# A change to a kernel

A Trainium2 kernel in Tile. Each change is traced through the code before it is run; then its result is given, and at the end why.

## The inputs

From the reference program:

~~~python
D_MODEL = 1024
BATCH = 1
SEQ = 256
DEPTH = 2
GRID_W = 64
CTX_LEN = 256
CHUNK = 64
CONV_K = 7
EPS = 1e-6
F32 = jnp.float32
M_HEADS = 16
M_HEAD_DIM = 64
M_INNER = M_HEADS * M_HEAD_DIM
M_GROUPS = 2
M_STATE = 128
M_CONV_DIM = M_INNER + 2 * M_GROUPS * M_STATE
M_IN = M_INNER + M_CONV_DIM + 2 * M_HEADS
R_HEADS = 16
R_HEAD_DIM = 64
R_W = R_HEADS * R_HEAD_DIM
R_DECAY_LORA = 64
R_AAA_LORA = 64
R_GATE_LORA = 160
R_IN = 3 * R_W + 2 * R_DECAY_LORA + 2 * R_AAA_LORA + R_GATE_LORA
R_GN_EPS = 64e-5
G_HEADS = 8
G_HEAD_DIM = 128
G_W = G_HEADS * G_HEAD_DIM
G_IN = 4 * G_W + 4 * G_HEADS
R_OFF = M_IN
G_OFF = R_OFF + R_IN
GATE_OFF = G_OFF + G_IN
N_IN = GATE_OFF + 3 * D_MODEL
D_FF = 4 * D_MODEL
kernel_name = 'hybrid_ssd_rwkv7_gdn_prefix_dit'
_first_inputs = setup_inputs
_narrow_inputs = setup_inputs
~~~

The reference program's inputs, by name, type and shape:

~~~text
x: float32 [1, 256, 1024]
c: float32 [1, 1024]
ctx: float32 [1, 256, 1024]
c_ctx: float32 [1024]
ada_w: float32 [2, 1024, 6144]
ada_b: float32 [2, 6144]
norm1_g: float32 [2, 1024]
norm2_g: float32 [2, 1024]
final_g: float32 [1024]
w_in: float32 [2, 1024, 13280]
m_conv_w: float32 [2, 7, 1536]
m_conv_b: float32 [2, 1536]
m_a_log: float32 [2, 2, 16]
m_dt_bias: float32 [2, 2, 16]
m_d: float32 [2, 16]
m_norm_g: float32 [2, 1024]
r_mu: float32 [2, 3488]
r_w0: float32 [2, 2, 1024]
r_w2: float32 [2, 2, 64, 1024]
r_a0: float32 [2, 2, 1024]
r_a2: float32 [2, 2, 64, 1024]
r_g2: float32 [2, 160, 1024]
r_k_k: float32 [2, 1024]
r_k_a: float32 [2, 1024]
r_r_k: float32 [2, 16, 64]
r_ln_g: float32 [2, 1024]
r_ln_b: float32 [2, 1024]
g_conv_w: float32 [2, 7, 3072]
g_a_log: float32 [2, 2, 8]
g_dt_bias: float32 [2, 2, 8]
g_norm_g: float32 [2, 128]
w_bm: float32 [2, 1024, 1024]
w_br: float32 [2, 1024, 1024]
w_bg: float32 [2, 1024, 1024]
w_out: float32 [2, 1024, 1024]
w_ff1: float32 [2, 1024, 4096]
w_ff2: float32 [2, 4096, 1024]
~~~

## The kernel

This version passes the check below. Parts that the changes do not touch are left out, as marked.

~~~python
import math
from contextlib import ExitStack
import concourse.bass as bass
import concourse.tile as tile
from concourse import mybir
from concourse.masks import make_identity
F32 = mybir.dt.float32
F32R = mybir.dt.float32r
AF = mybir.ActivationFunctionType
ALU = mybir.AluOpType
AX = mybir.AxisListType
D = 1024
T = 512
NL = 2
# ... lines 15 to 17 left out
GATE_OFF = 10208
# ... lines 19 to 21 left out
def weave(*parts):
    live = [[g, n, 0] for g, n in parts]
    while live:
        p = min(live, key=lambda e: (e[2] + 0.5) / e[1])
        p[2] += 1
        try:
            next(p[0])
        except StopIteration:
            live.remove(p)
            continue
        yield
def drain(g):
    for _ in g:
        pass
class Hybrid:
    def __init__(self, tc, ins, out, dbg=None):
        self.tc, self.nc, self.ins, self.out, self.dbg = tc, tc.nc, ins, out, dbg
# ... lines 39 to 41 left out
    def pool(self, name, bufs=1, space=None):
# ... lines 43 to 46 left out
    def act(self, out, in_, func, bias=0.0, scale=1.0, **kw):
        return self.nc.scalar.activation(out, in_, func, bias=bias, scale=scale, **kw)
    def tt(self, out, a, b, op=ALU.mult, eng=None):
        return (eng or self.nc.vector).tensor_tensor(out=out, in0=a, in1=b, op=op)
    def ts(self, out, a, s1, op0=ALU.mult, s2=None, op1=None, eng=None):
        e = eng or self.nc.vector
        if op1 is None:
            return e.tensor_scalar(out=out, in0=a, scalar1=s1, scalar2=None, op0=op0)
        return e.tensor_scalar(out=out, in0=a, scalar1=s1, scalar2=s2, op0=op0, op1=op1)
    def stt(self, out, a, s, b, op0=ALU.mult, op1=ALU.mult):
        return self.nc.vector.scalar_tensor_tensor(out=out, in0=a, scalar=s, in1=b, op0=op0, op1=op1)
    def mm(self, out, lhsT, rhs, start=True, stop=True, **kw):
        return self.nc.tensor.matmul(out, lhsT, rhs, start=start, stop=stop, **kw)
    def tr(self, out, in_):
        p = in_.shape[0]
        return self.nc.tensor.transpose(out, in_, self.ident[:p, :p])
    def dma(self, out, in_):
        return self.nc.sync.dma_start(out=out, in_=in_)
    def load(self, out, in_):
        return self.nc.sync.dma_start(out=out, in_=in_)
    def gen(self, shape=None, name="gen"):
        return self.ps.tile(shape or [128, 512], F32, tag="gen", name=name)
    def ggen(self, shape, name):
        return self.sp.tile(shape, F32, tag="ggen", name=name, bufs=1)
    def mmt(self, name="mm"):
        return self.mp.tile([128, T], F32, tag="mm", name=name)
# ... lines 73 to 77 left out
        self.tt(out, in_, e, ALU.pow, eng=self.nc.gpsimd)
    def consts(self, sp):
        nc, cp = self.nc, self.cp
        self.ident = cp.tile([128, 128], F32, name="ident")
# ... lines 82 to 85 left out
        gp = nc.gpsimd
# ... lines 87 to 91 left out
        self.mmask = cp.tile([128, 64], F32, name="mmask")
# ... lines 93 to 123 left out
        rows = sp.tile([128, 128], F32, name="crows")
        I = self.ins
        for li in range(NL):
# ... lines 127 to 129 left out
        ps = self.gen([128, 128], "bps")
# ... lines 131 to 136 left out
    def wblock(self, src, n=128, eng=None):
# ... lines 138 to 140 left out
            raw = self.wp.tile([128, kk, n], F32, tag="wraw", name="wraw", bufs=self.raw_bufs)
# ... lines 142 to 145 left out
    def split(self, pool, raw, shape, tag, eng=None):
# ... lines 147 to 149 left out
        self.tt(lo, raw, hi.bitcast(F32), ALU.subtract, eng=eng)
        return hi, lo
    def gemm(self, ps, w, a, t0=0, t1=T, m=128):
        ahi, alo = a
        n = 0
        for k, (whi, wlo) in enumerate(w):
# ... lines 156 to 158 left out
    def proj(self, li, col, m=128, t0=0, eng=None):
        w = self.wblock(self.ins["w_in"][li][:, col : col + m], m, eng)
        ps = self.mmt("pj")
        self.gemm(ps[0:m, t0:], w, self.h, t0, T, m)
        return ps
    def cond(self, p):
# ... lines 165 to 167 left out
        rows = p.tile([16, 128], F32, name="crw")
# ... lines 169 to 173 left out
        self.act(t, raw, AF.Tanh, scale=0.5)
# ... lines 175 to 178 left out
    def ada(self, li, blocks, pool):
# ... lines 180 to 183 left out
        for b in blocks:
# ... lines 185 to 192 left out
            S = pool.tile([128, 128], F32, tag="adaS", name="adaS", bufs=2)
# ... lines 194 to 200 left out
    def token_rms(self, x, pool, t0, n=1.0 / D):
        nc = self.nc
        acc = self.gen(name="nacc")
        for k in range(8):
            sq = pool.tile([128, T], F32, tag="nsq", name="nsq", bufs=3)
# ... lines 206 to 224 left out
    def norm_h(self, li, which, x, pool, t0=0, perm=False, rb=None):
# ... lines 226 to 229 left out
        B = mt[:, 3 * which]
        hhi = self.hp.tile([128, 8, T], F32R, tag="hhi", name="hhi")
        hlo = self.hp.tile([128, 8, T], F32R, tag="hlo", name="hlo")
        if rb is None:
            rb = self.token_rms(x, pool, t0)
        for k in range(8):
            t = pool.tile([128, T], F32, tag="nt", name="nt", bufs=3)
            for m, a in ((1, 0), (0, 256)):
# ... lines 238 to 241 left out
                src, hi, lo = t[:, sl], hhi[:, k, sl], hlo[:, k, sl]
                if perm and m == 0:
                    src = src.rearrange("p (r c) -> p c r", r=4)
# ... lines 245 to 249 left out
    def params(self, li, pp):
        nc, I = self.nc, self.ins
        pt = self.lp.tile([128, 4, 128], F32, name="ptab")
        rows = pp.tile([128, 4, 128], F32, name="prows")
        nc.gpsimd.memset(rows, 0.0)
        self.pc = {}
# ... lines 256 to 278 left out
        ps = self.gen(name="pps")
# ... lines 280 to 295 left out
    def scalars(self, li, sp):
        nc, I = self.nc, self.ins
# ... lines 298 to 301 left out
        with nc.allow_non_contiguous_dma(reason="a few columns"):
# ... lines 303 to 311 left out
        ps = self.mmt("sps")
# ... lines 313 to 328 left out
        self.act(e, e, AF.Exp, scale=-1.0)
# ... lines 330 to 365 left out
        last = sp.tile([64, 8], F32, name="slast")
# ... lines 367 to 384 left out
        for R, tk in ((R1, self.tokA), (R2, self.tokB)):
# ... lines 386 to 393 left out
        self.csM = lp.tile([128, 8, 16], F32, name="csM")
        self.dtM = lp.tile([128, 8, 16], F32, name="dtM")
        self.wM = lp.tile([128, 8, 16], F32, name="wM")
        for R, tk in ((cs[0:64], self.csM), (dt, self.dtM), (el, self.wM)):
            pt = self.gen(name="spm")
            for c in range(8):
                dup = sp.tile([64, 2, 64], F32, tag="sdup", name="sdup", bufs=2)
# ... lines 401 to 409 left out
    def shift_mix(self, ps, ti, out, m=128, t0=0):
        nc = self.nc
        s0 = t0 // 256
        u = self.rp.tile([128, 2, 258], F32, tag="smu", name="smu")
# ... lines 414 to 416 left out
        if isinstance(out, list):
            parts = [(out[s], ps[0:m, 256 * s : 256 * s + 256], u[0:m, s, 0:256]) for s in range(s0, 2)]
        else:
            o = out[0:m, t0:].rearrange("p (s t) -> p s t", s=2 - s0)
            parts = [(o, ps[0:m, t0:].rearrange("p (s t) -> p s t", s=2 - s0), u[0:m, s0:, 0:256])]
# ... lines 422 to 427 left out
    def rwkv_lora(self, li, gp):
        nc, I = self.nc, self.ins
        f = lambda ap: ap.bitcast(F32)
        a, b = slice(0, 64), slice(64, 128)
        LS = []
        gt = lambda: gp.tile([128, T], F32, tag="gt", name="gt")
        for i in range(2):
# ... lines 435 to 439 left out
            S = gp.tile([128, 2, T], F32R, tag=f"LS{i}", name="LS")
# ... lines 441 to 446 left out
        for hp in range(8):
# ... lines 448 to 463 left out
    def rwkv_gates(self, li, gp):
        nc, I = self.nc, self.ins
        t0 = 256 if li == NL - 1 else 0
# ... lines 467 to 522 left out
    def rwkv_proj(self, li, hp):
        nc, I, rp = self.nc, self.ins, self.rp
        last = li == NL - 1
        R = {}
        tiles = lambda tag: [rp.tile([128, 256], F32, tag=tag, name=tag, bufs=3) for _ in range(2)]
        for nm, i in (("k", 1), ("v", 2), ("r", 0)):
# ... lines 529 to 533 left out
            if nm == "k":
                R["kkn"] = kx = tiles("kkn")
                ps = self.gen([128, 4, 2], "kss")
                for q in range(2):
                    sq = rp.tile([128, 256], F32, tag="t3", name="ksq")
# ... lines 539 to 557 left out
    def rwkv_prep(self, li, hp, q):
        nc, rp = self.nc, self.rp
        skip = q == 0 and li == NL - 1
        cs_ = slice(128 * hp, 128 * hp + 128)
        sl = slice(256 * q, 256 * q + 256)
        ta = rp.tile([128, 2, 256], F32, tag="ta", name="ta")
# ... lines 564 to 567 left out
        S = {}
        cs = rp.tile([128, 2, 256], F32, tag="rcs", name="rcs")
# ... lines 570 to 581 left out
        PP = rp.tile([128, 2, 8, 33], F32, tag="PP", name="PP")
# ... lines 583 to 588 left out
        self.act(PI, PP, AF.Exp, scale=HALF_W)
        self.act(PP, PP, AF.Exp, scale=-HALF_W)
# ... lines 591 to 596 left out
        S.update(W=W, PC=PC)
        for e in range(2):
            p = slice(64 * e, 64 * e + 64)
            eng = nc.gpsimd if e else None
# ... lines 601 to 641 left out
        if not skip:
# ... lines 643 to 645 left out
            pb = self.gen([128, 256], "bon")
# ... lines 647 to 666 left out
    def rwkv_inv(self, S, q, U):
# ... lines 668 to 679 left out
        XT = rp.tile([128, 8, 32], F32, tag="XT", name="XT", bufs=2)
# ... lines 681 to 685 left out
    def rwkv_scan(self, li, hp, q, S, Unext):
        nc, rp = self.nc, self.rp
        skip = q == 0 and li == NL - 1
        U, W, KT, XT, PC = S["U"], S["W"], S["KT"], S["XT"], S["PC"]
        sl = slice(256 * q, 256 * q + 256)
        A = [self.sp.tile([128, 512], F32, tag="sc", name=f"rA{d}") for d in range(2)]
        for s in range(8):
            cc = (s, 7 - s)
            for d in range(2):
# ... lines 695 to 699 left out
                Z = rp.tile([128, 64], F32, tag="Z", name="Z", bufs=2)
# ... lines 701 to 736 left out
        gT = rp.tile([128, 256], F32, tag="gT", name="gT")
# ... lines 738 to 744 left out
        self.ts(st[:, 0], st[:, 0], 1.0 / 64)
        self.tt(y, y, st[:, 0].unsqueeze(2).to_broadcast([128, 4, 64]), ALU.subtract)
        ys = rp.tile([128, 4, 64], F32, tag="ryT", name="rys")
        self.act(ys, y, AF.Square)
        nc.vector.tensor_reduce(out=st[:, 1], in_=ys, axis=AX.X, op=ALU.add)
        self.ts(st[:, 1], st[:, 1], 1.0 / 64, ALU.mult, 64e-5, ALU.add)
        self.rsqrt(st[:, 2], st[:, 1], 4)
        self.tt(y, y, st[:, 2].unsqueeze(2).to_broadcast([128, 4, 64]))
        yield
        py = self.gen([128, 256], "ryT")
        for j in range(2):
            self.tr(py[:, 128 * j : 128 * j + 128], yf[:, 128 * j : 128 * j + 128])
        yT = rp.tile([128, 256], F32, tag="ryT", name="ryT")
        self.act(yT, py, AF.Identity, bias=self.pc["r_ln_b"][:, hp : hp + 1], scale=self.pc["r_ln_g"][:, hp : hp + 1])
        self.tt(yT, yT, S["bT"], ALU.add, eng=nc.gpsimd)
        self.tt(yT, yT, gT, eng=nc.gpsimd)
        self.dma(self.yD[li][1][128 * hp : 128 * hp + 128, sl], yT)
        yield
    def rwkv_chain(self, li):
        units = [(hp, q) for hp in range(8) for q in range(2)]
        n = len(units)
# ... lines 766 to 770 left out
        yield from self.rwkv_proj(li, 0)
        for i in range(n + 2):
            parts = []
            if 1 <= i <= n:
                hp, q = units[i - 1]
                inv = self.rwkv_inv(St[i - 1], q, Us[q])
                next(inv)
            if i >= 2:
                hp, q = units[i - 2]
                parts.append((self.rwkv_scan(li, hp, q, St[i - 2], Us[1]), self.N_RS))
            if 1 <= i <= n:
                parts.append((inv, self.N_RI))
            if i < n:
                hp, q = units[i]
                parts.append((self.rwkv_prep(li, hp, q), self.N_RA))
                if q == 1 and hp < 7:
                    parts.append((self.rwkv_proj(li, hp + 1), self.N_RP))
            yield from weave(*parts)
            if i < n:
                St[i] = self.S1
    def conv(self, ps, w, b, out, pool, t0=0):
        nc, n_act = self.nc, self.n_act
        s0 = t0 // 256
        ns = 2 - s0
        x = pool.tile([128, 2, 262], F32, tag="cin", name="cin")
        nc.gpsimd.memset(x[:, s0:, 0:3], 0.0)
        nc.gpsimd.memset(x[:, s0:, 259:262], 0.0)
        nc.scalar.copy(x[:, s0:, 3:259], ps[:, t0:].rearrange("p (s t) -> p s t", s=ns))
        xs = lambda k: x[:, s0:, k : k + 256]
        pa = None
        for i in range(n_act):
            pi = pool.tile([128, 2, 256], F32, tag="cpr", name="cpr", bufs=2)
            if i or b is None:
                self.act(pi[:, s0:], xs(6 - i), AF.Copy, scale=w(6 - i))
            else:
                self.act(pi[:, s0:], xs(6 - i), AF.Identity, bias=b, scale=w(6 - i))
            if i:
                self.tt(pa, pa, pi[:, s0:], ALU.add, eng=nc.gpsimd)
            else:
                pa = pi[:, s0:]
        acc = pa
        for k in range(0, 7 - n_act):
            self.stt(acc, xs(k), w(k), acc, ALU.mult, ALU.add)
        self.act(xs(0), acc, AF.Tanh)
        self.stt(out[:, t0:].rearrange("p (s t) -> p s t", s=ns), xs(0), 1.0, acc, ALU.add, ALU.mult)
    def zsilu(self, li, col, out, t0, pool):
        ps = self.proj(li, col, 128, t0)
        t = pool.tile([128, T], F32, tag="cpr", name="zt", bufs=2)
        self.act(t[:, t0:], ps[:, t0:], AF.Tanh, scale=0.5)
        self.stt(out[:, t0:], t[:, t0:], 1.0, ps[:, t0:], ALU.add, ALU.mult)
    def gdn_conv(self, li, ti, dst, a=0):
        ps = self.proj(li, G_OFF + 128 * ti, 128, a)
        yield
        self.conv(ps, lambda k: self.gconv_col(k, ti), None, dst, self.gp, a)
        yield
    def gdn_ss(self, x, a, tag, bufs=1):
        gp = self.gp
        ps = self.ggen([128, 4], "gss")
        sq = gp.tile([128, T], F32, tag="gsq", name="gsq")
        self.act(sq[:, a:], x[:, a:], AF.Square)
        for j in range(a // 128, 4):
            self.mm(ps[:, j : j + 1], sq[:, 128 * j : 128 * j + 128], self.ones[:, 0:1])
        se = gp.tile([128, 4], F32, tag=tag, name=tag, bufs=bufs)
        self.ts(se[:, a // 128 :], ps[:, a // 128 :], EPS, ALU.add)
        return se
    N_GA = 24
    def gdn_prep(self, li, h):
        nc, gp = self.nc, self.gp
        t0 = 256 if li == NL - 1 else 0
        j0 = t0 // 128
        KQ = gp.tile([128, 2, T], F32, tag="KQ", name="KQ", bufs=2)
# ... lines 842 to 844 left out
        bb = lambda ap, n: ap.unsqueeze(2).to_broadcast([128, ap.shape[1], n])
        E = gp.tile([128, 2, 4, 64], F32, tag="gE", name="gE", bufs=2)
        E2 = gp.tile([128, 4, 64], F32, tag="gE2", name="gE2")
        for hf in range(2):
            src = self.csG[li][hf, 16 + h : 64 : 32].rearrange("d t l -> d (t l)").unsqueeze(0).to_broadcast([64, 2, 256])
            self.load(E[64 * hf : 64 * hf + 64].rearrange("p d t l -> p d (t l)"), src)
        yield from self.gdn_conv(li, 8 + h, KQ[:, 0])
        for d in range(2):
            ct = bb(self.tokA[:, :, row(d)], 64)
            if d == 1:
                self.tt(E2, E[:, d], ct, ALU.max)
                self.tt(E2, ct, E2, ALU.subtract)
            self.tt(E[:, d], E[:, d], ct, ALU.min)
            self.tt(E[:, d], E[:, d], ct, ALU.subtract)
        self.act(E, E, AF.Exp)
        self.act(E2, E2, AF.Exp)
# ... lines 861 to 869 left out
        self.ts(ncc, cc, -1.0)
        yield
        pg = self.ggen([128, 4, 64], "ggr")
        for c in range(8):
            o = slice(64 * (c % 2), 64 * (c % 2) + 64)
            kc = KQ[:, 0, 64 * c : 64 * c + 64]
            self.mm(pg[o, c // 2], kc, kc)
        Mt = gp.tile([128, 2, 4, 64], F32, tag="gMt", name="gMt")
        for d in range(2):
            self.tt(Mt[:, d], pg, E2 if d else E[:, 0])
# ... lines 880 to 889 left out
        def rest():
            yield from self.gdn_conv(li, h, KQ[:, 1], t0)
            sq = self.gdn_ss(KQ[:, 1], t0, "gsk")
            self.rsqrt(qs[:, j0:], sq[:, j0:], 4 - j0)
            self.ts(qs[:, j0:], qs[:, j0:], 128.0**-0.5)
            for d in range(2):
                ed = E[:, d, j0:]
                self.tt(ed, ed, self.gmask[:, d].unsqueeze(1).to_broadcast([128, 4 - j0, 64]), eng=nc.gpsimd)
            yield
            pg = self.ggen([128, 4, 64], "ggr")
            for c in range(t0 // 64, 8):
                o = slice(64 * (c % 2), 64 * (c % 2) + 64)
# ... lines 902 to 915 left out
        XT = self.gXT[h % 2]
# ... lines 917 to 946 left out
    N_GB = 4
    def gdn_prep2(self, li, h):
        nc, gp = self.nc, self.gp
        t0 = 256 if li == NL - 1 else 0
        KQ, V = self.G
# ... lines 952 to 959 left out
        KE = gp.tile([128, 2, 4, 128], F32, tag="gKE", name="gKE")
# ... lines 961 to 965 left out
        self.Gs.update(nv=nv, KE=KE, KQ=KQ)
        yield
    N_GS = 8
    def gdn_scan(self, li, h, S_):
        nc, gp = self.nc, self.gp
        last = li == NL - 1
        t0 = 256 if last else 0
        nv, KE, E, KQ, XT, cc, qs = (S_[n] for n in ("nv", "KE", "E", "KQ", "XT", "cc", "qs"))
        S = gp.tile([128, 2, 128], F32, tag="gS", name="gS")
        nc.gpsimd.memset(S, 0.0)
        F = [self.sp.tile([128, 4, 128], F32, tag="gsc", name=f"gF{d}") for d in range(2)]
        osb = gp.tile([128, 4, 128], F32, tag="gos", name="gos")
        for q in range(2):
            skip = q == 0 and last
            for s in range(4):
                R = gp.tile([128, 128], F32, tag="gR", name="gR")
                VP = gp.tile([128, 128], F32, tag="gVP", name="gVP", bufs=2)
                for d in range(2):
                    c = 4 * q + (s if d == 0 else 3 - s)
                    t, hf = c // 2, c % 2
                    o, cl = slice(64 * hf, 64 * hf + 64), slice(64 * c, 64 * c + 64)
# ... lines 987 to 989 left out
                    self.mm(f[o, 0], KQ[:, 0, cl], S[:, d])
                    if not skip:
                        self.mm(f[o, 1], KQ[:, 1, cl], S[:, d])
                    nec = self.necs[o, d, t, h : h + 1]
                    self.stt(R[o], f[o, 0], nec, nv[o, t], ALU.mult, ALU.add)
                    self.mm(f[o, 0], XT[o, 4 * d + t], R[o])
                    if d == 0:
                        self.act(VP[o], f[o, 0], AF.Copy, scale=cc[o, 0, t : t + 1])
                    else:
                        nc.scalar.copy(VP[o], f[o, 0])
                    if not skip:
                        self.mm(f[o, 3], E[o, d, t], VP[o])
                    if not (q == 1 and s == 3):
                        self.mm(f[:, 2], KE[o, d, t], VP[o])
                        e0 = self.ELB[:, r_, c : c + 1]
                        self.stt(S[:, d], S[:, d], e0, f[:, 2], ALU.mult, ALU.add)
                    if not skip:
                        if s < 2:
                            self.act(osb[o, t], f[o, 1], AF.Copy, scale=ec)
# ... lines 1009 to 1013 left out
    N_GF = 4
    def gdn_finish(self, li, h):
        nc, gp = self.nc, self.gp
        t0 = 256 if li == NL - 1 else 0
        osb, qs = self.Go
        zs = gp.tile([128, T], F32, tag="gzs", name="gzs")
# ... lines 1020 to 1023 left out
        sq = gp.tile([128, 4, 128], F32, tag="gsq", name="gosq")
        self.act(sq[:, j0:], ob, AF.Square)
        st = gp.tile([128, 3, 4], F32, tag="gst", name="gst")
        a, b, c = (st[:, i, j0:] for i in range(3))
        nc.vector.tensor_reduce(out=a, in_=sq[:, j0:], axis=AX.X, op=ALU.add)
# ... lines 1029 to 1031 left out
        self.ts(a, a, EPS, ALU.add)
        self.rsqrt(c, a, n)
        self.tt(c, c, qv)
        yield
        self.tt(ob, ob, c.unsqueeze(2).to_broadcast([128, n, 128]))
        yield
        py = self.ggen([128, 4, 128], "gyT")
        for t in range(j0, 4):
            self.tr(py[:, t], osb[:, t])
        yT = gp.tile([128, T], F32, tag="gsq", name="gyT")
# ... lines 1042 to 1061 stand in the diff
        for X in self.gXT:
            self.nc.gpsimd.memset(X, 0.0)
        for h in range(9):
            scan = self.gdn_scan(li, h - 1, self.Gs) if h else None
            if h == 0:
                yield from self.gdn_prep(li, 0)
            elif h < 8:
                yield from weave((scan, self.N_GS), (self.gdn_prep(li, h), self.N_GA))
# ... lines 1070 to 1152 stand in the diff
                        self.tt(v8(o), v8(P[d]), self.tokB[:, 2 * q + c // 2, r0 : r0 + 8].unsqueeze(2).to_broadcast([128, 8, 64]))
                        offs.append((c // 2, o))
                if not (q == 1 and s == 3):
                    pst = self.sp.tile([128, 512], F32, tag="sc", name="mst")
                    self.mm(pst, Bt[64 * d : 64 * d + 64, c], xw[64 * d : 64 * d + 64, c])
                    el = self.ELB[:, 32 * d + 8 * g : 32 * d + 8 * g + 8, 4 * q + c].unsqueeze(2).to_broadcast([128, 8, 64])
# ... lines 1159 to 1192 stand in the diff
            self.ts(yt, yt, ss[:, 1:2], ALU.mult, 0.5, ALU.mult)
            yield
# ... lines 1195 to 1210 stand in the diff
            nc.scalar.copy(yhi[:, k, t0:], y[:, t0:])
            self.tt(ylo[:, k, t0:], y[:, t0:], yhi[:, k, t0:].bitcast(F32), ALU.subtract)
            if k % 4 == 3:
                yield
        for n in range(8):
            tg = bp.tile([128, T], F32, tag="tg", name="tg", bufs=2)
            c = 1024 * m + 128 * n
            self.load(tg[:, t0:], self.tD[li][c : c + 128, t0:])
            w = self.wblock(I[wn][li][:, 128 * n : 128 * n + 128], 128, eng())
            ps = self.mmt("yp")
            self.gemm(ps[:, t0:], w, (yhi, ylo), t0, T)
            dst = mixed[:, n, t0:] if first else tg[:, t0:]
            self.stt(dst, tg[:, t0:], 1.0, ps[:, t0:], ALU.add, ALU.mult)
            if not first:
                self.tt(mixed[:, n, t0:], mixed[:, n, t0:], tg[:, t0:], ALU.add)
            yield
    N_G = 10
    def residual(self, li, which, x, n, ps, t0):
        for m, a in ((1, 0), (0, 256)):
            if a >= t0:
                g = self.modT[:, li, 16 + 24 * which + n, m : m + 1]
                xs = x[:, n, a : a + 256]
                self.stt(xs, ps[:, a : a + 256], g, xs, ALU.mult, ALU.add)
# ... lines 1234 to 1241 stand in the diff
                    continue
                src, hi, lo = (z[:, k, a : a + 256] for z in (mixed, mhi, mlo))
                if li % 2 == 1 and a:
                    src = src.rearrange("p (c r) -> p r c", r=4)
                    hi, lo = (z.rearrange("p (r c) -> p r c", r=4) for z in (hi, lo))
                nc.scalar.mul(hi, src, 0.5)
                self.stt(lo, src, 0.5, hi.bitcast(F32), ALU.mult, ALU.subtract)
        yield
        for n in range(8):
            w = self.wblock(I["w_out"][li][:, 128 * n : 128 * n + 128], 128, eng())
            ps = self.mmt("op")
            self.gemm(ps[:, t0:], w, (mhi, mlo), t0, T)
            self.residual(li, 0, x, n, ps, t0)
            yield
    def mlp(self, li, x, mp, eng):
        nc, I = self.nc, self.ins
        t0 = 256 if li == NL - 1 else 0
        h = self.norm_h(li, 1, x, mp, t0)
        yield
        for g in range(4):
            fhi, flo = [], []
            for n in range(8):
                w = self.wblock(I["w_ff1"][li][:, 1024 * g + 128 * n : 1024 * g + 128 * n + 128], 128, eng())
# ... lines 1265 to 1271 left out
                nc.scalar.copy(fh[:, t0:], r[:, t0:])
                self.tt(fl[:, t0:], r[:, t0:], fh[:, t0:].bitcast(F32), ALU.subtract)
                fhi.append(fh)
                flo.append(fl)
                yield
            for n in range(8):
                w = self.wblock(I["w_ff2"][li][1024 * g : 1024 * g + 1024, 128 * n : 128 * n + 128], 128, eng())
                ps = self.mmt("f2")
                i = 0
                for k, (whi, wlo) in enumerate(w):
                    for a, b in ((whi, fhi), (whi, flo), (wlo, fhi)):
                        self.mm(ps[:, t0:], a, b[k][:, t0:], start=(i == 0), stop=(i == 23))
# ... lines 1284 to 1287 left out
    def load_x(self, pool):
# ... lines 1289 to 1291 left out
        self.dma(raw[:, 0:2], self.ins["ctx"][0].rearrange("(j p) d -> p j d", p=128))
        self.dma(raw[:, 2:4], self.ins["x"][0].rearrange("(j p) d -> p j d", p=128))
        yield
        for k in range(8):
            ps = self.gen(name="xT")
            for j in range(4):
                self.tr(ps[:, 128 * j : 128 * j + 128], raw[:, j, 128 * k : 128 * k + 128])
            nc.vector.tensor_copy(x[:, k], ps)
        self.x = x
    def final(self, x, pool):
        nc = self.nc
        rows = pool.tile([8, 128], F32, name="fgr")
        self.dma(rows, self.ins["final_g"].rearrange("(r p) -> r p", p=128))
        pg = self.gen([128, 8], "fgp")
        self.tr(pg, rows)
# ... lines 1307 to 1310 left out
        for k in range(8):
# ... lines 1312 to 1314 left out
            for j in range(2):
                self.tr(ps[:, 128 * j : 128 * j + 128], xs[:, 128 * j : 128 * j + 128])
            nc.scalar.copy(out[:, :, 128 * k : 128 * k + 128], ps[:, 0:256].rearrange("p (j c) -> p j c", j=2))
        for j in range(2):
            self.dma(self.out[0, 128 * j : 128 * j + 128], out[:, j])
    def run(self):
        nc, tc = self.nc, self.tc
        dbg = self.dbg or {}
        which = dbg.get("mix", "rgm")
        stop = dbg.get("stop")
        with ExitStack() as ctx:
            self.dp = ctx.enter_context(tc.tile_pool(name="dram", bufs=4, space=bass.MemoryType.DRAM))
            dp1 = ctx.enter_context(tc.tile_pool(name="dram1", bufs=1, space=bass.MemoryType.DRAM))
            self.cp = ctx.enter_context(self.pool("consts"))
            self.hp = ctx.enter_context(self.pool("hp"))
            dt = lambda shp, nm: [dp1.tile(shp, F32, name=f"{nm}{i}") for i in range(NL)]
# ... lines 1331 to 1336 stand in the diff
            self.condD = dp1.tile([128, 8, 32], F32, name="condD")
            self.yinit = dp1.tile([128, 8, 32], F32, name="yinitD")
            self.ps = ctx.enter_context(self.psum("ps", 2))
            lay = [ExitStack() for _ in range(NL)]
            wr = [ExitStack() for _ in range(NL)]
            def open_layer(li):
                self.lp = lay[li].enter_context(self.pool(f"lp{li}"))
                wp = wr[li].enter_context(self.pool(f"wr{li}", 3))
                return wp
            wp = open_layer(0)
            with self.pool("nx") as p, self.psum("mn", 2) as self.mp:
# ... lines 1348 to 1351 left out
                drain(lx)
                x = self.x
                rb = self.token_rms(x, p, 0)
                drain(self.ada(0, range(4), p))
# ... lines 1356 to 1358 left out
                self.dma(xD, x)
            for li in range(dbg.get("layers", NL)):
                with lay[li] as s:
                    with ExitStack() as s2:
# ... lines 1363 to 1368 left out
                        self.ig = s2.enter_context(self.pool(f"ig{li}"))
                        self.rp = s2.enter_context(self.pool(f"rp{li}"))
                        rc = self.rwkv_chain(li) if "r" in which else iter(())
                        with self.pool(f"pre{li}") as pre:
                            def first():
                                yield from self.rwkv_lora(li, pre)
                                yield from weave((self.rwkv_gates(li, pre), 8), (itake(rc, 16), 16))
# ... lines 1376 to 1382 stand in the diff
                    def eng():
                        flip[0] += 1
                        return nc.vector if li == NL - 1 and flip[0] % 3 == 0 else nc.gpsimd
                    with ExitStack() as s2:
                        self.raw_bufs, self.wk, self.n_act = 2, 8, 2
                        self.wp = s2.enter_context(self.pool(f"wm{li}", 2))
                        self.sp = s2.enter_context(self.psum(f"sq{li}", 4))
                        self.mp = s2.enter_context(self.psum(f"mq{li}", 2))
                        bp = s2.enter_context(self.pool(f"bp{li}"))
                        self.jp = s2.enter_context(self.pool(f"jp{li}"))
                        mc = self.mamba_chain(li) if "m" in which else iter(())
                        if stop == f"mix{li}":
                            drain(mc)
                            for m in range(3):
                                self.dump(f"y{li}_{m}", self.yD[li][m])
                            return
                        def two():
                            yield from self.merge(li, 1, "w_br", bp, mixed, True, eng)
                            yield from self.merge(li, 2, "w_bg", bp, mixed, False, eng)
                        drain(weave((mc, 2 * self.N_M), (two(), 2 * self.N_G)))
                    with ExitStack() as s2:
# ... lines 1404 to 1408 left out
                        self.dma(x, xD)
                        bp = s2.enter_context(self.pool(f"bo{li}"))
                        ap = s2.enter_context(self.pool(f"ad{li}"))
                        ad = self.ada(0, range(4, 12), ap) if li == 0 else iter(())
                        drain(weave((self.merge(li, 0, "w_bm", bp, mixed, False, eng), self.N_G), (ad, 8)))
                        drain(self.w_out(li, x, mixed, bp, eng))
                        self.dump(f"x1_{li}", x)
                        self.dma(xD, x)
                if li < NL - 1:
                    wp = open_layer(li + 1)
                with ExitStack() as s2:
# ... lines 1420 to 1423 left out
                    self.dma(x, xD)
# ... lines 1425 to 1427 left out
                    if li < NL - 1:
                        self.params(li + 1, ap)
                    drain(weave((self.mlp(li, x, mp, eng), self.N_F), (ad, 12)))
                    self.dump(f"x2_{li}", x)
                    if li < NL - 1:
                        self.dma(xD, x)
# ... lines 1434 to 1443 left out
_INS = ["x", "c", "ctx", "c_ctx", "ada_w", "ada_b", "norm1_g", "norm2_g", "final_g", "w_in",
        "m_conv_w", "m_conv_b", "m_a_log", "m_dt_bias", "m_d", "m_norm_g",
# ... lines 1446 to 1449 left out
def kernel(**inputs):
    import numpy as _np
    import concourse.bacc as _bacc
    from concourse.bass_utils import run_bass_kernel_spmd as _run
# ... lines 1454 to 1464 left out
~~~

## The check

Each version is built for the chip and then run in the instruction-level simulator with its race detector on. The run must end, and the outputs must be finite and agree with the reference within bounds. A version can fail by a data race, a semaphore race, a deadlock, NaN or inf, wrong values, a read of memory that it has not written, or a refusal by the build. The simulator fills memory that was never written with NaN and refuses most reads of bytes that still belong to an earlier tile. Tile gives a tile its slot at its first write; tiles of one tag take their slots in the order in which the code first writes them, while other ready work may be reordered; a deadlock over slots is found when the kernel is built. The race detector takes semaphore waits and drains, with what follows from them, as order. Queue order serves between TensorE's matmuls and transposes, except in the row-tile case below; on another engine it does not order a compute instruction's write after an earlier compute instruction's read, whatever the distance. It also counts as data races, when nothing orders them, two engines on one PSUM bank and 32-partition quadrant, reads included; two matmuls from different row tiles of one tiling mode into one bank and quadrant; and two Pool instructions in which different Q7 cores both read or both write the same 16 partitions, the cores being counted from each operand's start partition. A wait on an engine's compute instruction covers its earlier compute instructions. Most reads of SBUF or PSUM bytes last written under another tensor's name are refused, padding included.

## Change 1, to the kernel above

~~~diff
--- before.py
+++ after.py
@@ -1042,20 +1042,35 @@
         self.stt(yT[:, t0:], py.rearrange("p t v -> p (t v)")[:, t0:], self.pc["g_norm_g"][:, 0:1], zs[:, t0:], ALU.mult, ALU.mult)
         self.dma(self.yD[li][2][128 * h : 128 * h + 128, t0:], yT[:, t0:])
         yield
+    N_AH = 44
     def ahead(self, li):
         nc, gp = self.nc, self.gp
         t0 = 256 if li == NL - 1 else 0
-        for i in range(32):
-            o = gp.tile([128, T], F32, tag="gzs", name="ahead")
-            if i % 4 == 3:
-                n = i // 4
+        todo = []
+        for i in range(8):
+            todo += [("t", 3 * i + j) for j in range(3)] + [("z", i)] + [("c", 3 * i // 2 + j) for j in range(1 + i % 2)]
+        for kind, n in todo:
+            new = lambda: gp.tile([128, T], F32, tag="gzs", name="ahead")
+            rows = slice(128 * n, 128 * n + 128)
+            if kind == "z":
+                o = new()
                 self.zsilu(li, 128 * n, o, t0, gp)
-                self.dma(self.zD[li][128 * n : 128 * n + 128, t0:], o[:, t0:])
+                self.dma(self.zD[li][rows, t0:], o[:, t0:])
+            elif kind == "t":
+                ps = self.proj(li, GATE_OFF + 128 * n, 128, t0)
+                o = new()
+                self.act(o[:, t0:], ps[:, t0:], AF.Tanh, scale=0.5)
+                self.dma(self.tD[li][rows, t0:], o[:, t0:])
             else:
-                n = 3 * (i // 4) + i % 4
-                ps = self.proj(li, GATE_OFF + 128 * n, 128, t0)
-                self.act(o[:, t0:], ps[:, t0:], AF.Tanh, scale=0.5)
-                self.dma(self.tD[li][128 * n : 128 * n + 128, t0:], o[:, t0:])
+                a = t0 if n >= 10 else 0
+                ps = self.proj(li, 1024 + 128 * n, 128, a)
+                o = new()
+                self.conv(ps, lambda k: self.pc["mconv"][:, 12 * k + n : 12 * k + n + 1], self.pc["m_conv_b"][:, n : n + 1], o, gp, a)
+                if n < 10:
+                    for d in range(2):
+                        self.dma(self.dupD[li][rows, :, d], o.rearrange("p (c l) -> p c l", l=64))
+                if n < 8 or n >= 10:
+                    self.dma(self.xcD[li][rows, t0:], o[:, t0:])
             yield
     def gdn_chain(self, li):
         self.gXT = [self.gp.tile([128, 8, 64], F32, name=f"gXT{i}") for i in range(2)]
@@ -1070,83 +1085,96 @@
             else:
                 yield from scan
             yield from weave(*([(self.gdn_prep2(li, h), self.N_GB)] if h < 8 else []), *([(self.gdn_finish(li, h - 1), self.N_GF)] if h else []))
-    N_M = 50
+    N_M = 36
     def mamba_chain(self, li):
-        for g in range(2):
-            yield from self.mamba_group(li, g)
-    def mamba_group(self, li, g):
-        nc, I, jp = self.nc, self.ins, self.jp
-        last = li == NL - 1
-        t0 = 256 if last else 0
-        X = jp.tile([128, 4, T], F32, tag="mX", name="mX")
-        B = jp.tile([128, T], F32, tag="mB", name="mB")
-        C = jp.tile([128, T], F32, tag="mC", name="mC")
-        for ti, dst, a in [(8 + g, B, 0)] + [(4 * g + i, X[:, i], 0) for i in range(4)] + [(10 + g, C, t0)]:
-            ps = self.proj(li, 1024 + 128 * ti, 128, a)
-            yield
-            self.conv(ps, lambda k, ti=ti: self.pc["mconv"][:, 12 * k + ti : 12 * k + ti + 1], self.pc["m_conv_b"][:, ti : ti + 1], dst, jp, a)
-            yield
-        Dd = jp.tile([128, 8], F32, tag="mD", name="mD")
-        self.dma(Dd, I["m_d"][li][8 * g : 8 * g + 8].unsqueeze(0).to_broadcast([128, 8]))
-        H = jp.tile([128, 2, 512], F32, tag="mH", name="mH")
-        nc.gpsimd.memset(H, 0.0)
-        self.mzs = None
-        for q in range(2):
-            yield from self.mamba_seq(li, g, q, X, B, C, Dd, H, q == 0 and last)
-    def mamba_seq(self, li, g, q, X, B, C, Dd, H, skip_out):
+        units = [(g, q) for g in range(2) for q in range(2)]
+        yield from self.mamba_prep(li, *units[0])
+        for i, (g, q) in enumerate(units):
+            S = self.mS
+            parts = [(self.mamba_seq(li, g, q, S), 8)]
+            if i + 1 < len(units):
+                parts.append((self.mamba_prep(li, *units[i + 1]), 7))
+            yield from weave(*parts)
+    def mamba_prep(self, li, g, q):
         nc, jp = self.nc, self.jp
+        skip = q == 0 and li == NL - 1
         t0 = 256 * q
         h8 = slice(8 * g, 8 * g + 8)
-        xd = None if skip_out else jp.tile([128, 4, 512], F32, tag="mxd", name="mxd")
-        xw = jp.tile([128, 4, 512], F32, tag="mxw", name="mxw")
-        Bt = jp.tile([128, 4, 128], F32, tag="mBt", name="mBt")
+        v8 = lambda ap: ap.rearrange("p (h d) -> p h d", h=8)
+        XX = jp.tile([128, 4, 4, 128], F32, tag="mXX", name="mXX")
+        BB = jp.tile([128, 4, 128], F32, tag="mBB", name="mBB")
+        tl = lambda shape, tag, b=2: jp.tile(shape, F32, tag=tag, name=tag, bufs=b)
+        S = self.mS = {}
+        dD, xD = self.dupD[li], self.xcD[li]
+        self.load(BB, dD[1024 + 128 * g : 1152 + 128 * g, 4 * q : 4 * q + 4].rearrange("p c d l -> p (c d l)"))
+        for i in range(4):
+            o = 512 * g + 128 * i
+            self.load(XX[:, i], dD[o : o + 128, 4 * q : 4 * q + 4].rearrange("p c d l -> p (c d l)"))
+        if not skip:
+            C, X, Z, E, xd = tl([128, 256], "mC"), tl([128, 4, 256], "mX"), tl([128, 4, 256], "mZ"), tl([128, 8, 4, 64], "mE"), tl([128, 4, 512], "mxd")
+            S.update(C=C, X=X, Z=Z, E=E, xd=xd)
+            for d in range(2):
+                src = self.csD[li][32 * d + 8 * g : 32 * d + 8 * g + 8, t0 : t0 + 256].unsqueeze(0).to_broadcast([64, 8, 256])
+                self.load(E[64 * d : 64 * d + 64].rearrange("p h c l -> p h (c l)"), src)
+            self.load(C, xD[1280 + 128 * g : 1408 + 128 * g, t0 : t0 + 256])
+            for D_, t in ((xD, X), (self.zD[li], Z)):
+                self.load(t, D_[512 * g : 512 * g + 512, t0 : t0 + 256].rearrange("(i p) t -> p i t", p=128))
+        yield
+        xw, Bt = tl([128, 4, 512], "mxw"), tl([128, 4, 128], "mBt")
+        S.update(xw=xw, Bt=Bt)
         pb = self.gen([128, 4, 128], "mbt")
-        v8 = lambda ap: ap.rearrange("p (h d) -> p h d", h=8)
-        dupl = lambda ap: ap.unsqueeze(1).to_broadcast([128, 2, 64])
         for c in range(4):
-            tc0 = t0 + 64 * c
-            dup = jp.tile([128, 5, 2, 64], F32, tag="mdup", name="mdup", bufs=2)
-            nc.gpsimd.tensor_copy(dup[:, 4], dupl(B[:, tc0 : tc0 + 64]))
-            nc.gpsimd.tensor_copy(dup[:, 0:4], X[:, :, tc0 : tc0 + 64].unsqueeze(2).to_broadcast([128, 4, 2, 64]))
-            self.tr(pb[:, c], dup[:, 4].rearrange("p a b -> p (a b)"))
+            self.tr(pb[:, c], BB[:, c])
+        nc.scalar.copy(Bt, pb)
+        for c in range(4):
             px = self.gen([128, 512], "mxt")
             for i in range(4):
-                self.tr(px[:, 128 * i : 128 * i + 128], dup[:, i].rearrange("p a b -> p (a b)"))
+                self.tr(px[:, 128 * i : 128 * i + 128], XX[:, i, c])
             self.tt(v8(xw[:, c]), v8(px), self.wM[:, 4 * q + c, h8].unsqueeze(2).to_broadcast([128, 8, 64]))
-            if not skip_out:
+            if not skip:
                 self.tt(v8(xd[:, c]), v8(px), self.dtM[:, 4 * q + c, h8].unsqueeze(2).to_broadcast([128, 8, 64]))
             yield
-        nc.scalar.copy(Bt, pb)
-        if not skip_out:
-            E = jp.tile([128, 8, 4, 64], F32, tag="mE", name="mE")
+        if skip:
+            return
+        cst = self.csM[:, 4 * q : 4 * q + 4, h8].rearrange("p c h -> p h c").unsqueeze(3).to_broadcast([128, 8, 4, 64])
+        self.tt(E, E, cst, ALU.min)
+        self.tt(E, E, cst, ALU.subtract)
+        self.act(E, E, AF.Exp)
+        yield
+        pc_ = self.gen([128, 4, 64], "mcb")
+        for c in range(4):
             for d in range(2):
-                src = self.csD[li][32 * d + 8 * g : 32 * d + 8 * g + 8, t0 : t0 + 256].unsqueeze(0).to_broadcast([64, 8, 256])
-                self.dma(E[64 * d : 64 * d + 64].rearrange("p h c l -> p h (c l)"), src)
-            cst = self.csM[:, 4 * q : 4 * q + 4, h8].rearrange("p c h -> p h c").unsqueeze(3).to_broadcast([128, 8, 4, 64])
-            self.tt(E, E, cst, ALU.min)
-            yield
-            self.tt(E, E, cst, ALU.subtract)
-            self.act(E, E, AF.Exp)
-            yield
-            pc_ = self.gen([128, 4, 64], "mcb")
-            for c in range(4):
-                tc0 = t0 + 64 * c
-                for d in range(2):
-                    self.mm(pc_[64 * d : 64 * d + 64, c], B[:, tc0 : tc0 + 64], C[:, tc0 : tc0 + 64])
-            cb = jp.tile([128, 4, 64], F32, tag="mcb", name="mcb")
-            self.tt(cb, pc_, self.mmask.unsqueeze(1).to_broadcast([128, 4, 64]))
-            self.tt(E.rearrange("p h c l -> p h (c l)"), E.rearrange("p h c l -> p h (c l)"), cb.rearrange("p c l -> p (c l)").unsqueeze(1).to_broadcast([128, 8, 256]))
-            yield
+                self.mm(pc_[64 * d : 64 * d + 64, c], BB[:, c, 0:64], C[:, 64 * c : 64 * c + 64])
+        cb = tl([128, 4, 64], "mcb", 1)
+        self.tt(cb, pc_, self.mmask.unsqueeze(1).to_broadcast([128, 4, 64]))
+        self.tt(E.rearrange("p h c l -> p h (c l)"), E.rearrange("p h c l -> p h (c l)"), cb.rearrange("p c l -> p (c l)").unsqueeze(1).to_broadcast([128, 8, 256]))
+        yield
+    def mamba_seq(self, li, g, q, S):
+        nc, jp = self.nc, self.jp
+        skip = q == 0 and li == NL - 1
+        t0 = 256 * q
+        v8 = lambda ap: ap.rearrange("p (h d) -> p h d", h=8)
+        if q == 0:
+            self.mH = H = jp.tile([128, 2, 512], F32, tag="mH", name="mH")
+            nc.gpsimd.memset(H, 0.0)
+            self.mDD = DD = jp.tile([128, 4, 128], F32, tag="mDD", name="mDD")
+            col = jp.tile([128, 4], F32, tag="mD", name="mD")
+            with nc.allow_non_contiguous_dma(reason="a column"):
+                for e in range(2):
+                    self.load(col[64 * e : 64 * e + 64], self.ins["m_d"][li][8 * g + e : 8 * g + 8 : 2].unsqueeze(0).to_broadcast([64, 4]))
+            for i in range(4):
+                self.ts(DD[:, i], self.ident, col[:, i : i + 1])
+        H, DD = self.mH, self.mDD
+        xw, Bt = S["xw"], S["Bt"]
         offs = []
         P = [None, None]
         for s in range(4):
             for d in range(2):
                 c = s if d == 0 else 3 - s
-                tc0 = t0 + 64 * c
-                if not skip_out:
+                if not skip:
                     if s % 2 == 0:
                         P[d] = self.sp.tile([128, 512], F32, tag="sc", name=f"mof{d}")
-                    self.mm(P[d][64 * (c % 2) : 64 * (c % 2) + 64], C[:, tc0 : tc0 + 64], H[:, d])
+                    self.mm(P[d][64 * (c % 2) : 64 * (c % 2) + 64], S["C"][:, 64 * c : 64 * c + 64], H[:, d])
                     if s % 2 == 1:
                         o = jp.tile([128, 512], F32, tag=f"mo{d}", name=f"mo{d}", bufs=2)
                         r0 = 32 * d + 8 * g
@@ -1159,34 +1187,32 @@
                     self.tt(v8(H[:, d]), v8(H[:, d]), el, eng=nc.gpsimd)
                     self.tt(H[:, d], H[:, d], pst, ALU.add)
             yield
-        if skip_out:
+        if skip:
             return
-        if self.mzs is None:
-            self.mzs = jp.tile([128, 4, T], F32, tag="mzs", name="mzs")
-            a = 256 if li == NL - 1 else 0
-            self.load(self.mzs[:, :, a:], self.zD[li][512 * g : 512 * g + 512, a:].rearrange("(i p) t -> p i t", p=128))
+        E, X, Z, xd = S["E"], S["X"], S["Z"], S["xd"]
         for t in range(2):
-            yt = jp.tile([128, 512], F32, tag="my", name="my")
-            px = self.gen([128, 512], "mxn")
-            tk = t0 + 128 * t
+            yt = jp.tile([128, 512], F32, tag="my", name="my", bufs=2)
+            tk = slice(128 * t, 128 * t + 128)
+            py = self.gen([128, 512], "myd")
             for i in range(4):
-                self.tr(px[:, 128 * i : 128 * i + 128], X[:, i, tk : tk + 128])
-            self.tt(v8(yt), v8(px), Dd.unsqueeze(2).to_broadcast([128, 8, 64]))
-            py = self.gen([128, 512], "myd")
-            for c in range(2):
-                for h in range(8):
-                    self.mm(py[64 * c : 64 * c + 64, 64 * h : 64 * h + 64], E[:, h, 2 * t + c], xd[:, 2 * t + c, 64 * h : 64 * h + 64])
-            self.tt(yt, yt, py, ALU.add)
-            yield
+                for c in range(2):
+                    o = slice(64 * c, 64 * c + 64)
+                    tc = slice(128 * t + 64 * c, 128 * t + 64 * c + 64)
+                    self.mm(py[o, 128 * i : 128 * i + 128], X[:, i, tc], DD[:, i], start=True, stop=False)
+                    for h in (2 * i, 2 * i + 1):
+                        hs = slice(64 * h, 64 * h + 64)
+                        self.mm(py[o, hs], E[:, h, 2 * t + c], xd[:, 2 * t + c, hs], start=False, stop=h % 2 == 1)
+            first = True
             for tt_, o in offs:
                 if tt_ == t:
-                    self.tt(yt, yt, o, ALU.add, eng=nc.gpsimd)
+                    self.tt(yt, py if first else yt, o, ALU.add)
+                    first = False
             pz = self.gen([128, 512], "mzt")
             for i in range(4):
-                self.tr(pz[:, 128 * i : 128 * i + 128], self.mzs[:, i, tk : tk + 128])
+                self.tr(pz[:, 128 * i : 128 * i + 128], Z[:, i, tk])
             self.tt(yt, yt, pz)
-            sq = jp.tile([128, 512], F32, tag="mdup", name="msq", bufs=2)
-            ss = jp.tile([128, 2], F32, tag="mss", name="mss")
+            sq = jp.tile([128, 512], F32, tag="msq", name="msq", bufs=2)
+            ss = jp.tile([128, 2], F32, tag="mss", name="mss", bufs=2)
             self.act(sq, yt, AF.Square, scale=0.5, accum_out=ss[:, 0:1])
             self.ts(ss[:, 0:1], ss[:, 0:1], 1.0 / 512, ALU.mult, EPS, ALU.add)
             self.rsqrt(ss[:, 1:2], ss[:, 0:1], 1)
@@ -1195,16 +1221,16 @@
             pT = self.gen([128, 4, 128], "myT")
             for i in range(4):
                 self.tr(pT[:, i], yt[:, 128 * i : 128 * i + 128])
-            yT = jp.tile([128, 4, 128], F32, tag="myT", name="myT")
+            yT = jp.tile([128, 4, 128], F32, tag="myT", name="myT", bufs=2)
             for i in range(4):
                 self.act(yT[:, i], pT[:, i], AF.Copy, scale=self.pc["m_norm_g"][:, 4 * g + i : 4 * g + i + 1])
-            self.dma(self.yD[li][0][512 * g : 512 * g + 512, tk : tk + 128].rearrange("(i p) t -> p i t", p=128), yT)
+            self.dma(self.yD[li][0][512 * g : 512 * g + 512, t0 + 128 * t : t0 + 128 * t + 128].rearrange("(i p) t -> p i t", p=128), yT)
             yield
     def merge(self, li, m, wn, bp, mixed, first, eng):
         nc, I = self.nc, self.ins
         t0 = 256 if li == NL - 1 else 0
-        yhi = bp.tile([128, 8, T], F32R, tag="yhi", name="yhi")
-        ylo = bp.tile([128, 8, T], F32R, tag="ylo", name="ylo")
+        yhi = self.hp.tile([128, 8, T], F32R, tag="hhi", name="yhi")
+        ylo = self.hp.tile([128, 8, T], F32R, tag="hlo", name="ylo")
         for k in range(8):
             y = bp.tile([128, T], F32, tag="yk", name="yk", bufs=2)
             self.dma(y[:, t0:], self.yD[li][m][128 * k : 128 * k + 128, t0:])
@@ -1234,8 +1260,8 @@
     def w_out(self, li, x, mixed, bp, eng):
         nc, I = self.nc, self.ins
         t0 = 256 if li == NL - 1 else 0
-        mhi = bp.tile([128, 8, T], F32R, tag="yhi", name="mhi")
-        mlo = bp.tile([128, 8, T], F32R, tag="ylo", name="mlo")
+        mhi = self.hp.tile([128, 8, T], F32R, tag="hhi", name="mhi")
+        mlo = self.hp.tile([128, 8, T], F32R, tag="hlo", name="mlo")
         for k in range(8):
             for a in (0, 256):
                 if a < t0:
@@ -1331,6 +1357,7 @@
             self.csD, self.ecsD = dt([64, T], "csD"), dt([64, T], "ecsD")
             self.csG, self.elD = dt([2, 64, 4, 64], "csG"), dt([64, 8], "elD")
             self.zD, self.tD = dt([D, T], "zD"), dt([3 * D, T], "tD")
+            self.dupD, self.xcD = dt([1280, 8, 2, 64], "dupD"), dt([1536, T], "xcD")
             self.gD, self.lD = dt([D, T], "gD"), dt([D, 4, T], "lD")
             self.yD = [[dp1.tile([D, T], F32, name=f"yD{i}_{m}") for m in range(3)] for i in range(NL)]
             xD = dp1.tile([128, 8, T], F32, name="xD")
@@ -1376,7 +1403,7 @@
                             drain(weave((self.scalars(li, pre), 24), (first(), 34)))
                         self.gp = s2.enter_context(self.pool(f"gp{li}"))
                         gc = self.gdn_chain(li) if "g" in which else iter(())
-                        drain(weave((rc, 400), (self.ahead(li), 34), (gc, 8 * (self.N_GA + self.N_GS + self.N_GB + self.N_GF))))
+                        drain(weave((rc, 400), (self.ahead(li), 34 * self.N_AH // 32 + 12), (gc, 8 * (self.N_GA + self.N_GS + self.N_GB + self.N_GF))))
                     mixed_p = s.enter_context(self.pool(f"mx{li}"))
                     mixed = mixed_p.tile([128, 8, T], F32, name="mixed")
                     flip = [0]
~~~

### Trace

1. The diff, hunk by hunk.
 - `ahead`: 32 items become a `todo` list of t, z and c kinds. c runs `conv` in pool `gp` (tags `cin`, `cpr`, `gzs`) and writes `dupD`, `xcD`.
 - `mamba_chain`: four units, with `mamba_prep` of the next woven with `mamba_seq` of the current. New jp tags are `mXX`, `mBB`, `mZ`, `mDD`, `msq`; several tags get two slots.
 - `mamba_seq`: the D term moves into the PSUM group `py`, and `offs` are added on Vector.
 - `merge`, `w_out`: hi/lo tiles move from `bp` to `hp` tags `hhi`, `hlo`.
 - `run`: new DRAM tiles and a new weave weight.

2. The list. The c index is `3 * i // 2 + j`, `j in range(1 + i % 2)`: i=0 gives 0; i=1 gives 1,2; i=2 gives 3; i=3 gives 4,5; i=4 gives 6; i=5 gives 7,8; i=6 gives 9; i=7 gives 10,11. All twelve appear once. t gives 24 and z gives 8, so 44 = `N_AH`. The weight 34*44//32+12 = 58 only sets pace; `weave` runs every generator to its end.

3. Who writes what prep reads? For n<10, `a` is 0, so `o` is whole and both halves d of `dupD` rows 128n.. are written: [128,8,64] from [128,8,64]. Rows 0..1279 are covered. `BB` reads 1024+128g..1151+128g (n=8,9) and `XX` reads 512g+128i (n=0..7). `xcD` gets n<8 and n=10,11 from `t0:`; `C` reads rows 1280+128g. In layer 1 `C`, `X` and `Z` are loaded only for q=1, columns 256..511, which is the written part. `XX` and `BB` at q=0 in layer 1 read `dupD` chunks 0..3, written because a=0. The column range closes it.

4. Layout. `dupD[row,c,d,l]` flattened over (c d l) puts 128 values (d,l) in `XX[:, i, c]`. Its transpose has partition 64d+l and column channel, the same as the old `dup` product. `Bt[64 * d : 64 * d + 64, c]` matches. `pc_` takes `BB[:, c, 0:64]` and `C[:, 64c:..]`, both K=128, giving [64,64]. Legal.

5. DMA shapes: `self.load(XX[:, i], ...rearrange("p c d l -> p (c d l)"))` pairs [128,4,128] with [128,512]. Is that refused? Element counts are 512 each per partition, and both sides are contiguous in the free dimension, so the bytes map in order. The Trainium skill does not state that the two patterns need equal shapes; the builder's own shape check is not visible. This stays a remaining risk, not a finding.

6. `conv` in `gp`: `cin` and `cpr` already exist there for `gdn_conv`, and `gzs` for the items, so `gp` gains no tag. Could the slots cycle? `zs` of `gdn_finish` is held over yields in the single `gzs` slot. An ahead conv traced in between can fill `cin` and `cpr`, and its last `stt` waits for `zs` to be read. The rest of the printed `gdn_finish` uses `gsq`, `gst`, `gyT` and existing `osb`; it needs no `cin`, `cpr` or `gzs`. The woven `gdn_prep2` shows only `gKE` and products of `KQ`, `V`. A later `gdn_conv` waits behind but feeds the next head, not this finish. `zs` is therefore read, the slot frees, and `o` is written. Lines 1020 to 1023 are left out; no cycle appears in what is printed.

7. Does the conv hold mm banks longer? `nc.scalar.copy(x...)` reads `ps` before anything needs `gzs`, so the bank is released earlier than in the Tanh item. Weights come from `self.pc`, which the old `mamba_group` read in the following phase, so they live past this one. `params(li)` precedes the phase for the gdn and rwkv columns too.

8. Unit chain. `S = self.mS` is taken before `weave` starts the next prep, and the next prep rebinds `self.mS`; unit i keeps its own dictionary. First trip: (0,0) seq with (0,1) prep. Middle: (0,1) with (1,0), then (1,0) with (1,1). Last: (1,1) alone. A skipped unit stores only `xw`, `Bt`, and its seq returns before touching `E`. Two-slot tags: unit i+2's prep is traced with seq i+1, after seq i ended, so each released slot has its readers in earlier code. `mXX`, `mBB` have readers only inside prep. `mH`, `mDD` are remade at g=1, q=0, after seq (0,1).

9. PSUM slots. `gen` has two. Each prep step allocates and empties `pb`, `px` or `pc_` before its yield. In seq, `py` is read by the first `offs` add, then `pz`, then after a yield `pT`; none is held over a yield.

10. The group in `py`, a 2 KiB bank. For i=0, c=0: `start=True` on partitions 0..63, columns 0..127 clears the bits of quadrants 0,1 and overwrites; h=0,1 with `start=False` land on columns 0..63 and 64..127, where bits are set, and add. c=1 works on quadrants 2,3, whose bits are separate. For i=1, c=0 the start clears columns 0..127 too, but that group is complete and, per the Trainium skill's page on PSUM, only bits are cleared, not data. i=3 is the same. Could the i=1 start be issued before the i=0 adds? Tile's bank tracking gives two TensorE instructions on a bank queue order, so code order holds. All operands have K=128, hence no differing row tiles. The stop only at odd h has no effect on data: the same page says `last_mm` changes nothing.

11. The D values. `m_d[8g+e : 8g+8 : 2]` has 4 entries, heads 8g+e+2i. Partition 64e+p of `X[:, i]` is head 8g+2i+e, so `DD[:, i] = ident * col[:, i]` gives X transposed times D in columns 128i... Correct. The non-contiguous source is inside the allow block.

12. `offs`: d=0 gives c=1 then 3 (t=0,1); d=1 gives c=2 then 0 (t=1,0). Each t has two, so `first` always fires and `py` enters the sum. `tt(yt, py, o)` has one PSUM input on Vector. `tt(yt, yt, pz)` likewise. Legal.

13. `hp` tags: is `self.h` still read when `merge` overwrites `hhi`? The second phase's `proj` calls were in `mamba_group`, now gone; `zsilu` is called in `ahead` and earlier. `merge` 1, 2, 0 and `w_out` run one after another, then `norm_h` writes fresh tiles. In layer 1 only `t0:` is written and read. Closed by the removal of `self.proj` from the mamba code.

14. Space. New jp: 8192+2048+2048+8192+8192+16384+16384+16384+4096+1024+4096+2048+8192+4096+4096+4096 = 109568 bytes plus small tiles. Old: 8192+2048+2048+2096+4096+4096+8192+8192+2048+5120+8192+1024+8192+8192+2048+2048 = 75824. Growth is 33744; `bp` loses 32768. Net is about 1 KiB, and the total cannot be formed from the printed lines. PSUM stays at 2+4+2 banks.

15. Weighing. No data, order or value fault was found. The riskiest new access is the `start=True` clear inside the shared `py` bank, closed by each i's adds preceding the next start in TensorE order. Remaining doubts are the unequal DMA shapes and the 1 KiB of growth. The forecast is that the version passes.

Verdict before the run: it passes the check (chance of passing: 75 in 100).

### Result

The version deadlocked.

~~~text
DeadlockException: Deadlock detected!
Tile smu_4327 (needed by I-4328, InstMemset from kernel.py::414) is waiting for a slot of tag 'smu' (without tag= or offset=, a tile's tag is its name) of pool 'rp0' (bufs=1); all of that tag's slots are held by smu_3662.
Tile cin_3158 (needed by I-3159, InstMemset from kernel.py::796) is waiting for a slot of tag 'cin' (without tag= or offset=, a tile's tag is its name) of pool 'gp0' (bufs=1); all of that tag's slots are held by cin_3081.
Tile pj_3055 (needed by I-3056, InstMatmult from kernel.py::59) is waiting for a slot of tag 'mm' of pool 'mp0' (bufs=1); all of that tag's slots are held by pj_3018.
Tile whi_3351 (needed by I-3353, InstTensorCopy from kernel.py::149) is waiting for a slot of tag 'whi' (without tag= or offset=, a tile's tag is its name) of pool 'wr0' (bufs=3); all of that tag's slots are held by whi_3045, whi_3051, whi_3345.
Tile wraw_3480 (needed by I-3481, InstDMACopy from kernel.py::64) is waiting for a slot of tag 'wraw' (without tag= or offset=, a tile's tag is its name) of pool 'wr0' (bufs=2); all of that tag's slots are held by wraw_3349, wraw_3474.
Tile PP_6075 (needed by I-6076, InstMemset from kernel.py::584) is waiting for a slot of tag 'PP' (without tag= or offset=, a tile's tag is its name) of pool 'rp0' (bufs=1); all of that tag's slots are held by PP_5024.
Tile gT_5648 (needed by I-5649, InstDMACopy from kernel.py::66) is waiting for a slot of tag 'gT' (without tag= or offset=, a tile's tag is its name) of pool 'rp0' (bufs=1); all of that tag's slots are held by gT_4666.
Tile ta_5852 (needed by I-5853, InstDMACopy from kernel.py::66) is waiting for a slot of tag 'ta' (without tag= or offset=, a tile's tag is its name) of pool 'rp0' (bufs=1); all of that tag's slots are held by ta_4943.
[cut]
~~~

## Trying a fix

The printed lines of the message, which is cut, hold a ring of two one-slot tags. `pj_3055` waits for the `mm` slot of `pj_3018`, and `cin_3158` waits for the `cin` slot of `cin_3081`. `gdn_conv` traces its `proj` (likely `pj_3018`) and yields before `conv`. In that gap `ahead` traces a whole c item: its `proj` (`pj_3055`) and its `conv` (`cin_3081`). The memset takes `cin`, but the copy into it needs `pj_3055`, hence `pj_3018` released. Its release is the copy into `cin_3158`, behind `cin_3081`. The new `self.conv` in `ahead` set this off. A repair must let no `mm` tile wait over a yield for `cin`. Tracing `proj` and `conv` together in `gdn_conv` does so without another slot. The other printed `conv` call is already joined to its `proj`.

~~~diff
--- before.py
+++ after.py
@@ -820,6 +820,6 @@
         self.stt(out[:, t0:], t[:, t0:], 1.0, ps[:, t0:], ALU.add, ALU.mult)
     def gdn_conv(self, li, ti, dst, a=0):
+        yield
         ps = self.proj(li, G_OFF + 128 * ti, 128, a)
-        yield
         self.conv(ps, lambda k: self.gconv_col(k, ti), None, dst, self.gp, a)
         yield
~~~

Both users of `cin` now take `mm` and `cin` in one unbroken step, so their order is the same on both tags and the ring cannot form. The number of yields stays, so `weave` makes the same choices, and no tile or byte is added. What remains is hidden by the first fault: a left-out line of `rwkv_proj` or `gdn_finish` holding a shared slot, or the new `py` group. These keep the forecast below certainty. Chance of passing: 82 in 100.

The patched version passed the check.

The run confirms that joining `proj` and `conv` in `gdn_conv` removes the ring and that no second fault lay behind it; the patched version was not run on a chip. The patch cures the fault for the check with no added slot and keeps the whole change. It gives up tracing the `gdn_conv` projection one yield ahead of its `conv`. Giving the `ahead` conv its own `cin` tag would be another place, at 2096 bytes per partition before padding, untested. By the printed lines it would break this ring too, since the copy out of `pj_3018` would no longer stand behind `cin_3081`. So the sentence "A repair must let no `mm` tile wait over a yield for `cin`" is stricter than needed.

## Why change 1 failed

The rule that decides the case is in the check's text: tiles of one tag are first written in code order, while other ready work may be reordered. Two such users therefore form no ring over a pair of one-slot tags when the same user comes first on both tags, and a yield between the two takings lets another generator come first on the second tag. Before the change the same yield was harmless, because `ahead` took `mm` but never `cin`.

On a chip. The build stops while the instructions are being ordered, so no program exists and nothing reaches a chip.

The trace in hindsight. Step 6 went wrong. It asked whether `zs` in `gzs` could be held, and dismissed the other side with "A later `gdn_conv` waits behind but feeds the next head". It never placed an `ahead` conv inside a `gdn_conv` already suspended at its own `yield`, so "no cycle appears in what is printed" is false. Step 7, "the bank is released earlier than in the Tanh item", assumed that the copy could run; the copy also needs a `cin` slot. Step 9 counted `gen` slots and not `mm` in this phase; the "2+4+2 banks" of step 14 is the later phase.

The order was printed: `ps = self.proj(...)`, `yield`, `self.conv(...)`, beside `pool.tile([128, 2, 262], F32, tag="cin", name="cin")` without `bufs`. The single `mm` bank was likely deducible: `gen` has 2, the pairs `rA{d}` and `gF{d}` need 2 each, and `ggen` has 1. That makes 7 of the 8 banks of PSUM.

To carry over. When a woven generator gains a call that takes slots of a shared tag, test it at each yield where another generator already holds a slot that the call also needs and has yet to take that same tag. With one slot in each tag, a single holder is enough to close the ring. Check also a tag whose first write, such as a memset, does not depend on the tile being held.
